# A change to a kernel

A Trainium2 kernel in raw Bass. Each change is traced through the code before it is run; then its result is given, and at the end why.

## The inputs

From the reference program:

~~~python
D_MODEL = 1024
BATCH = 1
SEQ = 2048
DEPTH = 1
CHUNK = 64
Q_BLOCK = 128
MLA_HEADS = 8
MLA_NOPE = 64
MLA_ROPE = 32
MLA_V = 64
MLA_Q_RANK = 256
MLA_KV_RANK = 128
ROPE_THETA = 10000.0
D_MLA = MLA_HEADS * MLA_V
HG_HEADS = 4
HG_DK = 128
HG_DV = 128
D_HG = HG_HEADS * HG_DV
D_MIX = D_MLA + D_HG
IN_SIZES = (MLA_Q_RANK, MLA_KV_RANK, MLA_ROPE, HG_HEADS * HG_DK, HG_HEADS * HG_DV, HG_HEADS * HG_DK, HG_HEADS * HG_DV)
IN_COLS = sum(IN_SIZES)
N_GROUPS = 4
EXPERTS_PER_GROUP = 8
N_EXPERTS = N_GROUPS * EXPERTS_PER_GROUP
TOP_K = 2
D_EXPERT = 512
MOE_BLOCK = 128
RMS_EPS = 1e-6
LN_EPS = 1e-5
ALPHA = (2.0 * DEPTH) ** 0.25
BETA = (8.0 * DEPTH) ** -0.25
kernel_name = "hybrid_mla_hgrn2_hiermoe_deepnorm"
~~~

The reference program's inputs, by name, type and shape:

~~~text
x: float32 [1, 2048, 1024]
positions: int32 [1, 2048]
w_in: float32 [1, 1024, 2464]
q_norm_g: float32 [1, 256]
w_uq: float32 [1, 256, 768]
kv_norm_g: float32 [1, 128]
w_ukv: float32 [1, 128, 1024]
mla_out_g: float32 [1, 512]
hg_lb_logits: float32 [2, 512]
hg_norm_g: float32 [1, 128]
w_out: float32 [1, 1024, 1024]
ln1_g: float32 [1, 1024]
ln1_b: float32 [1, 1024]
w_router_group: float32 [1, 1024, 4]
b_router_group: float32 [1, 4]
w_router_expert: float32 [1, 1024, 32]
b_router_expert: float32 [1, 32]
w1: float32 [1, 32, 1024, 512]
w3: float32 [1, 32, 1024, 512]
w2: float32 [1, 32, 512, 1024]
ln2_g: float32 [1, 1024]
ln2_b: float32 [1, 1024]
~~~

## The kernel

This version passes the check below. Parts that the changes do not touch are left out, as marked.

~~~python
from contextlib import ExitStack
import numpy as np
import concourse.bass as bass
from concourse import mybir
F32 = mybir.dt.float32
I32 = mybir.dt.int32
U32 = mybir.dt.uint32
F32R = mybir.dt.float32r
ALU = mybir.AluOpType
ACT = mybir.ActivationFunctionType
AX = mybir.AxisListType.X
P = 128
SEQ, DM = 2048, 1024
KT = DM // P
# ... lines 15 to 18 left out
NG, EPG = 4, 8
NE = NG * EPG
DE = 512
NT = SEQ // P
# ... lines 23 to 47 left out
LATE = 4
EARLY = (NT - LATE) // 2
CHOOSE, PLACE = 21, 16
# ... lines 51 to 56 left out
        self.op, self.cell, self.sem = op, cell, sem
# ... lines 58 to 64 left out
def since(eng, sem, count):
    if not isinstance(count, int) or count > 0:
        eng.wait_ge(sem, count)
# ... lines 68 to 121 left out
def phase_a(nc, t, d):
    with ExitStack() as ctx:
        sb = lambda name, shape, dt=F32: ctx.enter_context(nc.sbuf_tensor(name, shape, dt))
        sems = []
        def sem(name):
            sems.append(nc.alloc_semaphore(name))
            return sems[-1]
        psum = lambda name: ctx.enter_context(nc.psum_tensor(name, [P, 512], F32))
# ... lines 130 to 159 left out
        PAIR = ((B[0], B[1]), (U[0], U[1]))
# ... lines 161 to 187 left out
        with nc.Block() as block:
# ... lines 189 to 384 left out
            def _(act):
# ... lines 386 to 417 left out
                def span(m, last):
# ... lines 419 to 452 left out
                    for i in range(2):
                        act.wait_ge(k_turned, m * 2 + 1 + i)
                        nc.scalar.copy(kt[:, i], heads(U[2 + i])).then_inc(kt_ready, 1)
# ... lines 456 to 464 left out
                def raws(j):
                    first, second = PAIR[j % 2]
# ... lines 467 to 470 left out
                    for n in range(2):
                        b = first[:, n * SPAN:(n + 1) * SPAN]
                        nc.scalar.copy(raw(j, n), b).then_inc(c_raw, 1)
                        nc.scalar.square(csq[:, j % 2, n, :], b).then_inc(c_sq, 1)
                    act.wait_ge(c_done, 2 * j + 2)
                    nc.scalar.copy(raw(j, 2), second[:, 0:SPAN]).then_inc(c_raw, 1)
                    nc.scalar.square(csq[:, j % 2, 2, :], second[:, 0:SPAN]).then_inc(c_sq, 1)
                    nc.scalar.copy(t["krp"][:, j * SPAN:(j + 1) * SPAN], second[:, SPAN:2 * SPAN]).then_inc(kr_ready, 1)
# ... lines 479 to 500 left out
            def _(v):
                def x_part(l):
                    for n in range(2):
                        at = slice(n * (KT // 2), (n + 1) * (KT // 2))
                        v.wait_ge(xh_ready, l * 2 + 1 + n)
                        v.tensor_tensor(xl[0][:, at], xt[:, at], xh[0][:, at].bitcast(F32), ALU.subtract).then_inc(xl_ready, 1)
                def split_half(part, w, k, n):
                    v.wait_ge(w_hi, part * 2 + 1 + k // (KT // 2))
                    lo = wl[w][:, k:k + KT // 2, 0:n]
                    v.tensor_tensor(lo, lo.bitcast(F32), wh[w][:, k:k + KT // 2, 0:n].bitcast(F32), ALU.subtract).then_inc(w_lo, 1)
# ... lines 511 to 513 left out
                def split_c():
                    for k in range(0, KT, KT // 2):
# ... lines 516 to 519 left out
                        v.tensor_tensor(wh["f"][:, at, W_F:W_KR + P], wl["f"][:, at, shared].bitcast(F32), wh["f"][:, at, shared].bitcast(F32),
                                        ALU.subtract).then_inc(w_lo, 1)
                bounds = [0]
                def step(ins):
                    bounds[0] += 1
                    ins.then_inc(bound, 1)
                    v.wait_ge(bound, bounds[0])
# ... lines 527 to 545 left out
                def span(m, last):
# ... lines 547 to 575 left out
                    v.tensor_tensor(lmx[:, :, 1:NC + 1], b4[:, :, :, C - 1], b4[:, :, :, C // 2 - 1], ALU.subtract).then_inc(carry, 1)
# ... lines 577 to 584 left out
                    v.tensor_tensor(bc, bc, mid, ALU.subtract).then_inc(centred, 1)
# ... lines 586 to 718 left out
def phase_b(nc, t, d):
    with ExitStack() as ctx:
        sb = lambda name, shape, dt=F32: ctx.enter_context(nc.sbuf_tensor(name, shape, dt))
        t["spent"] = []
        def sem(name):
            t["spent"].append(nc.alloc_semaphore(name))
            return t["spent"][-1]
        psum = lambda name, n=512: ctx.enter_context(nc.psum_tensor(name, [P, n], F32))
# ... lines 727 to 749 left out
        exp_done = sem("exp_done"); turned = sem("turned"); t_hi = sem("t_hi"); t_lo = sem("t_lo"); weighed = sem("weighed")
# ... lines 751 to 765 left out
        with nc.Block() as block:
# ... lines 767 to 791 left out
            def _(pe):
# ... lines 793 to 850 left out
                def turn(u):
# ... lines 852 to 859 left out
                    ins.then_inc(turned, 1)
# ... lines 861 to 879 left out
                def fold(n):
                    pe.wait_ge(o_copied, n + 1)
                    for i in range(2):
                        ins = pe.matmul(O[n % 2][:, 2 * P + i * VD:2 * P + (i + 1) * VD], oT[:, n % 2, i * P:(i + 1) * P], t["stack"][:],
                                        start=True, stop=True)
                    ins.then_inc(o_folded, 1)
# ... lines 886 to 902 left out
            def _(act):
                for c in range(4):
                    act.wait_ge(folded, c + 1)
                    for x in range(2):
                        half = slice(64 - 64 * x, 128 - 64 * x)
                        nc.scalar.copy(kh[half, x, c * 512:(c + 1) * 512], S[c][half, :]).then_inc(rope_copied, 1)
                def copy(p):
                    kind, h, c = p
                    m, at = PREP_NO[p], slice(c * 512, (c + 1) * 512)
                    b = S[S_AT["prep", p] % 4]
                    act.wait_ge(prep, m + 1)
                    if kind == "q":
                        half, no = slice(h % 2 * 64, h % 2 * 64 + 64), chunk_no(p)
                        if no >= 2:
                            act.wait_ge(q_lo, no - 1)
                        nc.scalar.copy(qst[half, no % 2], b[half, :]).then_inc(q_copied, 1)
                    elif kind == "k":
                        for x in range(2):
                            half = slice(x * 64, x * 64 + 64)
                            nc.scalar.copy(kh[half, key_slot(h + x), at], b[half, :]).then_inc(k_copied, 1)
                    else:
                        for x in range(2):
                            nc.scalar.copy(vs[:, (h + x) % 3, 4 * c:4 * c + 4, 0:VD],
                                           b[:].rearrange("p (i x c) -> p x i c", i=4, x=2)[:, x]).then_inc(v_hi, 1)
                def round_q(p):
# ... lines 928 to 930 left out
                    nc.scalar.copy(qh[:, no % QRING], qst[:, no % 2]).then_inc(q_hi, 1)
                def exp(n, i, j):
                    w, tile = width(n, i, j), 2 * n + i
                    if j == 0:
                        act.wait_ge(nmx_ready, tile + 1)
                        if n >= 2:
                            act.wait_ge(turned, UNIT_AT[n - 1])
# ... lines 938 to 941 left out
                def cast(u):
                    act.wait_ge(turned, u + 1)
# ... lines 944 to 946 left out
                    nc.scalar.copy(ph[:, u % RING, 0:w], T[u % NTB][:, 0:w]).then_inc(t_hi, 1)
                def copy_o(n):
# ... lines 949 to 951 left out
                    nc.scalar.copy(oT[:, n % 2], O[n % 2][:, 0:2 * P]).then_inc(o_copied, 1)
# ... lines 953 to 977 left out
            def _(pool):
                for no in range(NQC):
                    pool.wait_ge(q_hi, no + 1)
                    nc.gpsimd.tensor_tensor(ql[:, no % QRING], qst[:, no % 2], qh[:, no % QRING].bitcast(F32), ALU.subtract).then_inc(q_lo, 1)
# ... lines 982 to 987 left out
            def _(v):
# ... lines 989 to 991 left out
                def rope_rest(c):
                    for x in range(2):
                        half, at = slice(64 - 64 * x, 128 - 64 * x), slice(c * 512, (c + 1) * 512)
                        v.wait_ge(rope_copied, 2 * c + 1 + x)
                        v.tensor_tensor(kl[half, x, at], S[c][half, :], kh[half, x, at].bitcast(F32), ALU.subtract).then_inc(rope_lo, 1)
# ... lines 997 to 1014 left out
                def split_k(p):
                    kind, h, c = p
                    at, b = slice(c * 512, (c + 1) * 512), S[S_AT["prep", p] % 4]
                    for x in range(2):
                        half = slice(x * 64, x * 64 + 64)
                        v.wait_ge(k_copied, K_AT[PREP_NO[p]] + 1 + x)
                        v.tensor_tensor(kl[half, key_slot(h + x), at], b[half, :], kh[half, key_slot(h + x), at].bitcast(F32),
                                        ALU.subtract).then_inc(k_lo, 1)
                def split_v(p):
# ... lines 1024 to 1026 left out
                    for x in range(2):
                        rows = vs[:, (h + x) % 3, 4 * c:4 * c + 4]
                        v.tensor_tensor(rows[:, :, VD:2 * VD], b[:].rearrange("p (i x c) -> p x i c", i=4, x=2)[:, x],
                                        rows[:, :, 0:VD].bitcast(F32), ALU.subtract).then_inc(v_lo, 1)
# ... lines 1031 to 1050 left out
                def rest(u):
                    w = len(pair_halves(*UNITS[u])) * P
                    v.wait_ge(t_hi, u + 1)
                    v.tensor_tensor(pl[:, u % RING, 0:w], T[u % NTB][:, 0:w], ph[:, u % RING, 0:w].bitcast(F32),
                                    ALU.subtract).then_inc(t_lo, 1)
# ... lines 1056 to 1061 left out
                def divide(n):
# ... lines 1063 to 1067 left out
                    v.tensor_tensor(a[:, n % 4], O[n % 2][:, 2 * P:2 * P + 2 * VD].rearrange("p (i c) -> p i c", i=2),
                                    rin[:, both].unsqueeze(2).broadcast_to([P, 2, VD]), ALU.mult).then_inc(a_ready, 1)
# ... lines 1070 to 1085 left out
def choose(v, go, t, s, pair, w):
    logits = t["lg"][:, pair, :]
# ... lines 1088 to 1108 left out
def ranked(v, go, t, s, ranks, w):
    for i in range(w):
        go(v.tensor_tensor(s["rk"][:, i], ranks[:, 0, i], t["carry"][:], ALU.add))
        go(v.tensor_tensor(t["carry"][:], ranks[:, 1, i], t["carry"][:], ALU.add))
def spots(v, go, t, s, pair, w):
    four = lambda a: a.unsqueeze(3).broadcast_to([P, 2, w, P])
    go(v.tensor_tensor(s["pr"][:], t["oh"][:, :, pair, :], s["rk"][:].unsqueeze(1).broadcast_to([P, 2, w, NE]), ALU.mult))
# ... lines 1116 to 1122 left out
    go(v.tensor_copy(t["q"][:, :, pair], s["qq"][:]))
    go(v.tensor_tensor(t["at_row"][:, :, pair, :], t["rows"][:, R_BLOCK:R_BLOCK + P].unsqueeze(1).unsqueeze(1).broadcast_to([P, 2, w, P]),
                       four(s["sl"][:]), ALU.is_equal))
    go(v.tensor_tensor(t["at_tok"][:, :, pair, :], t["at_row"][:, :, pair, :].bitcast(F32),
                       t["token"][:, pair].unsqueeze(1).unsqueeze(3).broadcast_to([P, 2, w, P]), ALU.mult))
def route_scratch(sb, w):
    return {n: sb(f"r{w}_{n}", [P] + shape) for n, shape in (
        ("gmax", [w]), ("geq", [w, NG]), ("ix", [w]), ("eq", [w, NE]), ("e1", [w, NE]), ("e2", [w, NE]), ("m1", [w]), ("m2", [w]), ("both", [w, NE]),
        ("rk", [w, NE]), ("pr", [2, w, NE]), ("sl", [2, w]), ("qq", [2, w]), ("ranks", [2, w, NE]))}
class Chain:
    def __init__(self, eng, sem, base):
        self.eng, self.sem, self.base, self.n = eng, sem, base, 0
# ... lines 1135 to 1138 left out
def phase_c(nc, t, d):
    with ExitStack() as ctx:
        sb = lambda name, shape, dt=F32: ctx.enter_context(nc.sbuf_tensor(name, shape, dt))
        sem = lambda name: ctx.enter_context(nc.semaphore(name))
        psum = lambda name, n=512: ctx.enter_context(nc.psum_tensor(name, [P, n], F32))
        wr, rb, ga = (t[n] for n in ("wr", "rb", "ga"))
        g1 = sb("g1", [P, DM]); b1 = sb("b1", [P, DM])
        c_loaded = sem("c_loaded")
# ... lines 1147 to 1153 left out
        an = sb("an", [P, 2, 512])
        ah = sb("anT_hi", [P, 2, 4, P], F32R); al = sb("anT_lo", [P, 2, 4, P], F32R)
        hp = sb("hp", [P, 2, DM])
        st = sb("st", [P, 2, 2, 6])
# ... lines 1158 to 1164 stand in the diff
        L = psum("cL")
        r_loaded = sem("r_loaded"); x_loaded = sem("xc_loaded")
# ... lines 1167 to 1173 stand in the diff
        hd = d["h"].rearrange("(s i p) n -> s i p n", p=P, i=2)
        STEPS = NT // 2
        held = sem("hold_c")
        rs = route_scratch(sb, 2)
        r_consts = sem("route_consts"); routed = sem("route_steps"); cleared = sem("carry_cleared"); counted = sem("pair_counted")
        GROUP = CHOOSE + PLACE
        pair_at = lambda p: slice(2 * p, 2 * p + 2) if isinstance(p, int) else bass.ds(2 * p, 2)
# ... lines 1181 to 1184 left out
        def rows_of(m):
            return t["rts_first"] if isinstance(m, int) and m == 0 else rts
        def words(n):
            if n < 4:
                return t["wo_raw"][:, n]
            return hp[:, n - 4] if n < 6 else hT[:, n - 6].rearrange("p k n -> p (k n)")
        def steps(eng, step):
            step(0, True, False)
            step(1, False, False)
            with eng.Fori(2, STEPS - 1) as m:
                step(m, False, False)
            step(STEPS - 1, False, True)
        with nc.Block() as block:
            @block.sync
            def _(sp):
# ... lines 1200 to 1205 left out
                for name, src in (("wr", d["w_router"].rearrange("(k p) n -> p k n", p=P)), ("rb", d["b_router"].broadcast_to([P, NG + NE]))):
                    sp.dma_start(t[name][:], src).then_inc(c_loaded, 16)
                sp.dma_start(xs[:], xd[0]).then_inc(x_loaded, 16)
                sp.dma_start(g1[:], d["ln1_g"].broadcast_to([P, DM])).then_inc(g_loaded, 16)
                sp.dma_start(b1[:], d["ln1_b"].broadcast_to([P, DM])).then_inc(g_loaded, 16)
                for name in ("rows", "before", "token"):
                    sp.dma_start(t[name][:], d[name]).then_inc(r_consts, 16)
                def step(m, last):
                    if not last and (not isinstance(m, int) or m > 0):
                        sp.wait_ge(rl_ready, m * 2 + 2)
                        sp.dma_start(rts[:], rT[:, :, bass.ds((m + 1) * 2 * P, 2 * P)]).then_inc(r_loaded, 16)
                    if not last:
                        sp.wait_ge(a_norm, m * 2 + 2)
                        sp.dma_start(ap[:], ad[m + 1]).then_inc(a_loaded, 16)
                    for i in range(2):
                        if i == 1 and not last:
                            sp.wait_ge(res, m * 4 + 4)
                            sp.dma_start(xs[:], xd[m + 1]).then_inc(x_loaded, 16)
                        sp.wait_ge(h_ready, m * 2 + 1 + i)
                        sp.dma_start(hd[m, i], hp[:, i]).then_inc(stored[i], 16)
                        sp.dma_start(zd[m, i], hp[:, i]).then_inc(stored[i], 16)
                step(0, False)
                with sp.Fori(1, STEPS - 1) as m:
                    step(m, False)
                step(STEPS - 1, True)
                for i in range(2):
                    sp.wait_ge(stored[i], 32 * STEPS)
            @block.tensor
            def _(pe):
                def share(m, i, part):
                    if part == 1 and (not isinstance(m, int) or m > 0):
                        pe.wait_ge(res, m * 4 + 2 * i - 2)
                    opening = i == 0 and part == 1 and isinstance(m, int) and m == 0
                    if i == 0 and part == 0 and isinstance(m, int) and m == 0:
# ... lines 1240 to 1243 left out
                    for half in range(2):
                        at = slice(half * 512, (half + 1) * 512)
# ... lines 1246 to 1259 left out
                def turn_a(m, i):
                    pe.wait_ge(a_norm, m * 2 + i + 1)
                    if i > 0 or not isinstance(m, int) or m > 0:
                        pe.wait_ge(ah_ready, m * 2 + i)
                        pe.wait_ge(al_ready, m * 2 + i)
                    for k in range(4):
                        ins = pe.transpose(A[0][:, k * P:(k + 1) * P], an[:, i, k * P:(k + 1) * P], t["ident"][:])
# ... lines 1267 to 1285 stand in the diff
                    pe.matmul(L[:, 64:64 + 2 * NE], t["before"][:], both, start=True, stop=True)
                    pe.matmul(L[:, 64 + 2 * NE:64 + 4 * NE], t["ones"][:], both, start=True, stop=True).then_inc(counted, 1)
                def begin():
                    share(0, 0, 1)
                    share(0, 1, 1)
                    turn_a(0, 0)
                    turn_a(0, 1)
# ... lines 1293 to 1319 stand in the diff
                    if isinstance(m, int) and m == 0:
                        act.wait_ge(t["rts_first_loaded"], 16)
                    else:
# ... lines 1323 to 1332 stand in the diff
                            act.wait_ge(a_sum, m * 2 + i)
                        act.wait_ge(a_loaded, m * 16 + 16)
                        nc.scalar.activation(an[:, i, :], ap[:, i, :], ACT.Square,
                                             accum_out=ass[:, i:i + 1]).then_inc(a_sum, 1)
                    act.wait_ge(a_sum, m * 2 + 2)
                    if not first:
                        act.wait_ge(a_rs, m)
                    nc.scalar.activation(ars[:], ass[:], ACT.Sqrt, scale=1.0 / 512, bias=t["cols"][:, C_REPS:C_REPS + 1]).then_inc(a_root, 1)
                def norm_a(m, first):
                    act.wait_ge(a_rs, m + 1)
                    for i in range(2):
                        if not first:
                            act.wait_ge(a_turned, m * 2)
                        nc.scalar.activation(an[:, i, :], ap[:, i, :], ACT.Copy, scale=ars[:, i:i + 1]).then_inc(a_norm, 1)
                def step(m, first, last):
                    for i in range(2):
                        act.wait_ge(a_turned, m * 2 + 1 + i)
                        if not first:
                            act.wait_ge(mixed, m * 2 + i - 1)
                        nc.scalar.copy(ah[:, i], A[0][:].rearrange("p (k n) -> p k n", k=4)).then_inc(ah_ready, 1)
                    if not last:
                        measure_a(m + 1, False)
                    for i in range(2):
                        act.wait_ge(aggr, m * 2 + 1 + i)
                        if not first:
# ... lines 1358 to 1369 stand in the diff
                        split_r(0, 1)
                        measure_a(0, True)
                        norm_a(0, True)
                        act.wait_ge(ga_loaded, 16)
                    act.wait_ge(w_loaded[n], 16)
                    if k < 4:
                        nc.scalar.activation(wh[:, k], words(n), ACT.Copy, scale=ga[:, k:k + 1]).then_inc(wh_ready, 1)
# ... lines 1377 to 1383 stand in the diff
                with pool.Fori(0, STEPS) as m:
                    for i in range(2):
                        pool.wait_ge(h_steps, m * 4 + 2 * i + 2)
                        nc.gpsimd.tensor_tensor(hp[:, i], hp[:, i], b1[:], ALU.add).then_inc(h_ready, 1)
            @block.vector
# ... lines 1389 to 1400 stand in the diff
                def split_a(m, i):
                    v.wait_ge(ah_ready, m * 2 + i + 1)
                    v.tensor_tensor(al[:, i], A[0][:].rearrange("p (k n) -> p k n", k=4), ah[:, i].bitcast(F32),
                                    ALU.subtract).then_inc(al_ready, 1)
                def invert(m):
                    v.wait_ge(a_root, m + 1)
                    v.reciprocal(ars[:], ars[:]).then_inc(a_rs, 1)
                def step(m, first, last):
                    split_a(m, 0)
# ... lines 1410 to 1415 stand in the diff
                        v.wait_ge(mixed, m * 2 + 1 + i)
                        v.wait_ge(x_loaded, m * 16 + 16)
                        if not first:
                            v.wait_ge(stored[i], m * 32)
                            v.wait_ge(h_turned, m * 4 + 2 * i - 2)
                        for half in range(2):
                            sl = slice(half * 512, (half + 1) * 512)
# ... lines 1423 to 1434 left out
                        v.tensor_scalar(hp[:, i], hp[:, i], mv[:, i, 0:1], rstd[:, i:i + 1], ALU.subtract, ALU.mult).then_inc(h_steps, 1)
                        v.wait_ge(h_steps, m * 4 + 2 * i + 1)
                        if first and i == 0:
                            v.wait_ge(g_loaded, 32)
                        v.tensor_tensor(hp[:, i], hp[:, i], g1[:], ALU.mult).then_inc(h_steps, 1)
                        if i == 0 and not first:
# ... lines 1441 to 1447 stand in the diff
                                spots(v, go, t, rs, pair_at(m - 2), 2)
# ... lines 1449 to 1459 stand in the diff
                        split_r(0, 1)
                        invert(0)
                        v.wait_ge(ga_loaded, 16)
                    v.wait_ge(wh_ready, n + 1)
                    if k < 4:
                        v.scalar_tensor_tensor(wl[:, k], words(n), ga[:, k:k + 1], wh[:, k].bitcast(F32),
                                               ALU.mult, ALU.subtract).then_inc(wl_ready, 1)
                    else:
# ... lines 1468 to 1482 stand in the diff
        sem = lambda name: ctx.enter_context(nc.semaphore(name))
        rows = t["rows"]
        s = route_scratch(sb, LATE)
        gexp, ee = sb("d_exps", [P, NT, NG]), sb("ee", [P, NT])
        pgrp = sb("pgrp", [P, NT]); den = sb("den", [P, NT]); scaled = sb("d_gates", [P, 2, NT])
        nblk = sb("nblk", [P, NE]); over = sb("d_over", [P, 2, NT]); bend = sb("bend", [P, NE]); bbeg = sb("bbeg", [P, NE])
        where = sb("where", [P, 2, NT, NE]); bb = sb("bb", [P, 2, NT])
        at_blk = sb("at_blk", [P, 2, NT, NBP], F32R); at_gate = sb("at_gate", [P, 2, NT, 2, NBP], F32R)
        scaled_hi = sb("d_gates_hi", [P, 2, NT], F32R); scaled_lo = sb("d_gates_lo", [P, 2, NT])
        past = sb("past", [P, NE]); full = sb("full", [P, 1]); tails = sb("tails", [P, NRP])
        order = sb("order", [P, NRP + 3]); packed = sb("packed", [P, NRP])
        pad = sb("d_pad", [P, NBP]); away = sb("d_away", [P, NBP])
        rk = ctx.enter_context(nc.psum_tensor("dW", [P, 2, LATE, NE], F32))
        tk = ctx.enter_context(nc.psum_tensor("dT", [P, 512], F32))
        sh = ctx.enter_context(nc.psum_tensor("dS", [P, 512], F32))
        xr = ctx.enter_context(nc.psum_tensor("dX", [P, 512], F32))
        listed = sem("d_listed"); copied = sem("residual_copied"); steps = sem("dve_d_steps"); exps = sem("d_exps_done"); ranks = sem("d_ranks")
        tokens = sem("d_tokens"); gates = sem("d_shares")
        idx_ready, gathered = t["idx_ready"], t["gathered"]
        late = slice(NT - LATE, NT)
        at = {}
        nc.clear_and_free_semaphores(t["spent"])
        with nc.Block() as block:
            @block.vector
            def _(v):
                go = Chain(v, steps, 0)
                def step(ins, name=None):
                    go(ins)
                    if name:
                        at[name] = go.n
                rest = slice(NBP, 2 * NRP)
# ... lines 1514 to 1517 left out
                v.wait_ge(ranks, 1)
# ... lines 1519 to 1522 left out
                step(v.tensor_tensor_scan(bend[:], t["ones"][:, 0:NE], nblk[:], 0.0, ALU.mult, ALU.add))
                step(v.tensor_tensor(bbeg[:], bend[:], nblk[:], ALU.subtract))
                spots(v, go, t, s, late, LATE)
                every = lambda a: a.unsqueeze(1).unsqueeze(1).broadcast_to([P, 2, NT, NE])
# ... lines 1527 to 1586 left out
            def _(pe):
# ... lines 1588 to 1590 left out
                pe.matmul(rk[:, 1].rearrange("p n e -> p (n e)"), t["ones"][:], b, start=True, stop=True).then_inc(ranks, 1)
# ... lines 1592 to 1605 left out
            def _(pool):
                pool.wait_ge(idx_ready, 1)
                Hold("add", t["cell"], t["hold_e"])(nc.gpsimd, 0)
                nc.gpsimd.indirect_dma_start(out=t["xg"][:, 0], out_offset=None, in_=d["h"],
                                             in_offset=bass.IndirectOffsetOnAxis(ap=t["idx"][:, 0:1], axis=0)).then_inc(gathered, 16)
            @block.sync
            def _(sp):
                for name, k in (("w1", KT), ("w3", KT), ("w2", DE // P)):
                    src = d[name][0]
                    with sp.Fori(0, 1) as zero:
                        sp.dma_start(t[name + "_raw"][:, bass.ds(zero + k, k)].bitcast(F32), src).then_inc(t[name + "_loaded"], 16)
                sp.dma_start(d["z"][SEQ:SEQ + P], d["h"][0:P]).then_inc(copied, 16)
                sp.wait_ge(copied, 16)
def phase_e(nc, t, d):
    with ExitStack() as ctx:
        sb = lambda name, shape, dt=F32: ctx.enter_context(nc.sbuf_tensor(name, shape, dt))
        sem = lambda name: ctx.enter_context(nc.semaphore(name))
        psum = lambda name, n=512: ctx.enter_context(nc.psum_tensor(name, [P, n], F32))
# ... lines 1624 to 1678 left out
        def cell(eng, name, r):
# ... lines 1680 to 1703 left out
        with nc.Block() as block:
            @block.sync
            def _(sp):
                def load(w, e, side):
                    sp.dma_start(w.words(side).bitcast(F32), w.src[bass.ds(e, 1)].rearrange("o p k n -> p (o k) n")).then_inc(w.loaded[side], 16)
# ... lines 1709 to 1721 left out
                for name, src in (("g2", "ln2_g"), ("b2", "ln2_b")):
                    sp.dma_start(t[name][:], d[src].broadcast_to([P, DM])).then_inc(t["ln2_loaded"], 16)
# ... lines 1724 to 1733 left out
            def _(pool):
                hold = Hold("add", t["cell"], held)
                def hold_tail(before):
                    pool.wait_ge(t_held, before)
                    nc.gpsimd.tensor_tensor(t["cell"][:, 5:6], t["cell"][:, 4:5], t["cell"][:, 4:5], ALU.add).then_inc(t_held, 1)
                def gather(r, side, before):
# ... lines 1740 to 1745 left out
                    nc.gpsimd.indirect_dma_start(out=xg[:, side], out_offset=None, in_=d["h"],
                                                 in_offset=bass.IndirectOffsetOnAxis(ap=idx[:, 2 * side:2 * side + 1], axis=0)).then_inc(gathered, 16)
                def gather_tail(r, side, lo, scattered):
# ... lines 1749 to 1751 left out
                    nc.gpsimd.indirect_dma_start(out=xgt[:], out_offset=None, in_=d["h"],
                                                 in_offset=bass.IndirectOffsetOnAxis(ap=idx[0:TAIL, 2 * side + 1:2 * side + 2], axis=0)).then_inc(t_gathered, 16)
# ... lines 1754 to 1778 left out
                nc.gpsimd.indirect_dma_start(out=yt, out_offset=None, in_=d["h"],
                                             in_offset=bass.IndirectOffsetOnAxis(ap=idx[0:TAIL, 1:2], axis=0)).then_inc(t_stored, 16)
# ... lines 1781 to 1793 left out
            def _(pe):
# ... lines 1795 to 1818 left out
                def first(r, tails):
# ... lines 1820 to 1871 left out
                def second_tail(r, lo, turned, hi=w2.hi):
                    low = rest(w2, r)
                    pe.wait_ge(xl_ready, turned)
# ... lines 1875 to 1889 left out
                def turn_up_tail(lo, turned):
                    pe.wait_ge(t_sum, summed(lo, "up"))
                    pe.wait_ge(xs_lo, turned + 1)
# ... lines 1893 to 1917 left out
            def _(act):
                def x_part(r):
                    for n in range(2):
                        act.wait_ge(x_turned, r * 2 + 1 + n)
                        nc.scalar.copy(xh[:, 4 * n:4 * n + 4, :], four(X[n][:])).then_inc(xh_ready, 1)
                def split_hi(w, r, side, free, count):
# ... lines 1924 to 1926 left out
                    for half in range(2):
                        at = slice(half * (w.k // 2), (half + 1) * (w.k // 2))
                        nc.scalar.copy(w.hi[:, at], w.words(side)[:, at].bitcast(F32)).then_inc(w.hi_ready if half else w.hi_half, 1)
                def split_first(r, side, half):
# ... lines 1931 to 1935 left out
                    nc.scalar.copy(w1.hi[:, at], w1.words(side)[:, at].bitcast(F32)).then_inc(w1.hi_ready if half else w1.hi_half, 1)
                def x_tail(lo):
                    act.wait_ge(t_turned, lo + 2)
                    act.wait_ge(t_h, lo * len(H_DONE) + 1)
                    nc.scalar.copy(xs[:, :, 0:TAIL], eight(Z[:])).then_inc(xs_hi, 1)
# ... lines 1941 to 1946 left out
                def y_tail(lo):
# ... lines 1948 to 1950 left out
                    nc.scalar.copy(yt[:, 512:], X[1][TAIL:P, :]).then_inc(t_y_low, 1)
                def u_part(r):
# ... lines 1953 to 1955 left out
                    nc.scalar.copy(uh, four(U[:])).then_inc(uh_ready, 1)
                def u_tail(lo):
                    act.wait_ge(t_up_turned, lo + 2)
                    act.wait_ge(t_y, lo + 1)
                    nc.scalar.copy(us[:, :, 0:TAIL], four(Z[:, 0:K2 * TAIL])).then_inc(us_hi, 1)
                def h_tail(lo):
                    act.wait_ge(t_h, h_done(lo, "h1"))
                    act.wait_ge(t_up_turned, lo + 1)
                    nc.scalar.copy(upt[:], H1[TAIL:P, :]).then_inc(t_low, 1)
# ... lines 1965 to 1967 left out
                    nc.scalar.copy(gpt[:], H3[TAIL:P, :]).then_inc(t_low, 1)
# ... lines 1969 to 1990 left out
                def close(side):
# ... lines 1992 to 1994 left out
                    for half in range(2):
                        at = slice(half * (K2 // 2), (half + 1) * (K2 // 2))
                        nc.scalar.copy(last_hi[:, at], w2.words(side)[:, at].bitcast(F32)).then_inc(w2.hi_ready if half else w2.hi_half, 1)
# ... lines 1998 to 2005 left out
            def _(v):
# ... lines 2007 to 2009 left out
                def x_part(r):
                    for n in range(2):
                        v.wait_ge(xh_ready, r * 2 + 1 + n)
                        v.tensor_tensor(xl[:, 4 * n:4 * n + 4, :], four(X[n][:]), xh[:, 4 * n:4 * n + 4, :].bitcast(F32),
                                        ALU.subtract).then_inc(xl_ready, 1)
                def split_lo(w, r, side):
                    for half in range(2):
                        at = slice(half * (w.k // 2), (half + 1) * (w.k // 2))
                        v.wait_ge(w.hi_ready if half else w.hi_half, r + 1)
                        v.tensor_tensor(w.words(side)[:, at], w.words(side)[:, at].bitcast(F32), w.hi[:, at].bitcast(F32),
                                        ALU.subtract).then_inc(w.lo_ready if half else w.lo_half, 1)
                def x_tail(lo):
                    v.wait_ge(xs_hi, lo + 2)
                    v.tensor_tensor(xs[:, :, TAIL:P], eight(Z[:]), xs[:, :, 0:TAIL].bitcast(F32), ALU.subtract).then_inc(xs_lo, 1)
                def y_part(r, lo):
# ... lines 2025 to 2028 left out
                    v.tensor_scalar(sidx[:], t["home"][:].rearrange("p (a n) -> p a n", a=2)[:, :, bass.ds(r, 1)], 0.0, None, ALU.add).then_inc(home_ready, 1)
# ... lines 2030 to 2037 left out
                def u_part(r):
                    v.wait_ge(uh_ready, r + 1)
                    v.tensor_tensor(ul, four(U[:]), uh.bitcast(F32), ALU.subtract).then_inc(ul_ready, 1)
                def u_tail(lo):
                    v.wait_ge(us_hi, lo + 2)
                    v.tensor_tensor(us[:, :, TAIL:P], four(Z[:, 0:K2 * TAIL]), us[:, :, 0:TAIL].bitcast(F32), ALU.subtract).then_inc(us_lo, 1)
                def gate(r):
# ... lines 2045 to 2047 left out
                    v.tensor_scalar(gcol[:], t["share"][:, bass.ds(r, 1)], 1.0, None, ALU.mult).then_inc(gate_ready, 1)
                def h_tail(r, lo):
                    v.wait_ge(t_sum, lo * len(SUM) + 1)
                    v.tensor_scalar(gcolt[:], t["share"][0:TAIL, bass.ds(NRP + r, 1)], 1.0, None, ALU.mult).then_inc(t_sum, 1)
# ... lines 2052 to 2086 left out
                def close(side):
                    for half in range(2):
                        at = slice(half * (K2 // 2), (half + 1) * (K2 // 2))
                        v.wait_ge(w2.hi_ready if half else w2.hi_half, last + 1)
                        v.tensor_tensor(w2.words(side)[:, at], w2.words(side)[:, at].bitcast(F32), last_hi[:, at].bitcast(F32),
                                        ALU.subtract).then_inc(w2.lo_ready if half else w2.lo_half, 1)
# ... lines 2093 to 2100 left out
def phase_f(nc, t, d):
    with ExitStack() as ctx:
        sb = lambda name, shape, dt=F32: ctx.enter_context(nc.sbuf_tensor(name, shape, dt))
        sem = lambda name: ctx.enter_context(nc.semaphore(name))
# ... lines 2105 to 2116 left out
        with nc.Block() as block:
# ... lines 2118 to 2132 left out
            def _(act):
# ... lines 2134 to 2150 left out
                nc.scalar.copy(gp[:], g2[:]).then_inc(gain_ready, 1)
# ... lines 2152 to 2166 left out
            def _(v):
                hold = Hold("memset", t["cell"], held_v)
                def moment(i):
                    mean, less = mv[:, i, 0:1], mv[:, i, 1:2]
                    v.wait_ge(sums, i + 1)
                    v.scalar_tensor_tensor(less, mean, mean, s2[:, i:i + 1], ALU.mult, ALU.subtract).then_inc(spread, 1)
# ... lines 2173 to 2207 left out
def build(nc, d):
    with ExitStack() as ctx:
# ... lines 2210 to 2218 left out
        t["w_in_loaded"] = [ctx.enter_context(nc.semaphore(f"w_in_loaded{i}")) for i in range(len(W_PARTS) + 2)]
        t["x_loaded"] = ctx.enter_context(nc.semaphore("x_loaded"))
        t["rts_first_loaded"] = ctx.enter_context(nc.semaphore("rts_first_loaded"))
# ... lines 2222 to 2302 left out
~~~

## The check

Each version is built for the chip and then run in the instruction-level simulator with its race detector on. The run must end, and the outputs must be finite and agree with the reference within bounds. A version can fail by a data race, a semaphore race, a deadlock, NaN or inf, wrong values, a read of memory that it has not written, or a refusal by the build. The simulator fills memory that was never written with NaN and refuses most reads of bytes that still belong to an earlier tile. The race detector takes semaphore waits and drains, with what follows from them, as order. Queue order serves between TensorE's matmuls and transposes, except in the row-tile case below; on another engine it does not order a compute instruction's write after an earlier compute instruction's read, whatever the distance. It also counts as data races, when nothing orders them, two engines on one PSUM bank and 32-partition quadrant, reads included; two matmuls from different row tiles of one tiling mode into one bank and quadrant; and two Pool instructions in which different Q7 cores both read or both write the same 16 partitions, the cores being counted from each operand's start partition. A wait on an engine's compute instruction covers its earlier compute instructions. Most reads of SBUF or PSUM bytes last written under another tensor's name are refused, padding included.

## Change 1, to the kernel above

~~~diff
--- before.py
+++ after.py
@@ -1158,7 +1158,10 @@
         mv = sb("mv", [P, 2, 2])
         sd = sb("sd", [P, 2])
         rstd = sb("rstd", [P, 2])
-        hT = sb("hT", [P, 2, KT, P])
+        with ExitStack() as staging:
+            hT = staging.enter_context(nc.sbuf_tensor("hT", [P, 2, KT, P], F32))
+        hTh = sb("hT_hi", [P, KT, 2, P], F32R); hTl = sb("hT_lo", [P, KT, 2, P], F32R)
+        ws = sb("wr_split", [P, KT, P], F32R); lgT = sb("lg_turned", [P, 2 * P])
         A = [psum(f"cA{i}") for i in range(1)]
         M = [psum(f"cM{i}") for i in range(4)]
         H = [psum(f"cH{i}") for i in range(2)]
@@ -1167,7 +1170,8 @@
         a_loaded = sem("a_loaded"); g_loaded = sem("ln1_loaded"); a_sum = sem("a_sum"); a_root = sem("a_root"); a_rs = sem("a_rs"); a_norm = sem("a_norm"); a_turned = sem("a_turned"); ah_ready = sem("ah_ready"); al_ready = sem("al_ready"); rh_ready = sem("rh_ready"); rl_ready = sem("rl_ready"); wh_ready = sem("wh_ready"); wl_ready = sem("wl_ready")
         mixed = sem("mixed"); res = sem("res"); stats = sem("stats"); aggr = sem("aggr"); root = sem("root"); rstd_ready = sem("rstd_ready")
         normed = sem("normed"); h_steps = sem("h_steps"); h_ready = sem("h_ready"); stored = [sem("h_stored0"), sem("h_stored1")]
-        h_turned = sem("h_turned"); hT_dve = sem("hT_dve"); hT_act = sem("hT_act"); l_done = sem("l_done"); l_ready = sem("l_ready")
+        h_turned = sem("h_turned"); hT_lo = sem("hT_lo_ready"); hT_hi = sem("hT_hi_ready"); l_done = sem("l_done"); l_ready = sem("l_ready")
+        l_out = sem("l_out"); l_folded = sem("l_folded"); ws_cleared = sem("ws_cleared"); ws_hi = sem("ws_hi_ready"); ws_lo = sem("ws_lo_ready")
         rT = d["rT"].rearrange("(h p) n -> p h n", p=P)
         xd = d["x"][0].rearrange("(s i p) n -> s p i n", p=P, i=2)
         ad = d["a"].rearrange("(s i p) n -> s p i n", p=P, i=2)
@@ -1267,19 +1271,27 @@
                     ins.then_inc(a_turned, 1)
                 def route(n, i):
                     pe.wait_ge(h_ready, n + 1)
-                    pe.wait_ge(hT_dve, n)
-                    pe.wait_ge(hT_act, n)
+                    since(pe, hT_lo, n * 2)
                     for half in range(2):
                         for k in range(4):
                             ins = pe.transpose(H[half][:, k * P:(k + 1) * P], hp[:, i, (4 * half + k) * P:(4 * half + k + 1) * P], t["ident"][:])
                         ins.then_inc(h_turned, 1)
-                def logits(n, i):
-                    pe.wait_ge(hT_dve, n + 1)
-                    pe.wait_ge(hT_act, n + 1)
-                    pe.wait_ge(l_ready, n + 1)
+                def logits(p):
+                    pe.wait_ge(hT_lo, p * 4 + 4)
+                    if not isinstance(p, int) or p > 0:
+                        pe.wait_ge(l_ready, p)
+                        pe.wait_ge(routed, (p - 1) * GROUP + CHOOSE)
                     for k in range(KT):
-                        ins = pe.matmul(L[:, 0:NG + NE], hT[:, i, k, :], wr[:, k, :], start=(k == 0), stop=(k == KT - 1))
+                        pair = lambda x: x[:, k].rearrange("p i n -> p (i n)")
+                        pe.matmul(L[:, 0:2 * P], ws[:, k, :], pair(hTh), start=(k == 0), stop=False)
+                        ins = pe.matmul(L[:, 0:2 * P], ws[:, k, :], pair(hTl), start=False, stop=(k == KT - 1))
                     ins.then_inc(l_done, 1)
+                def fold(p):
+                    pe.wait_ge(l_out, p + 1)
+                    for i in range(2):
+                        ins = pe.matmul(L[:, 256 + i * (NG + NE):256 + (i + 1) * (NG + NE)], lgT[:, i * P:(i + 1) * P],
+                                        t["stack"][:, 0:NG + NE], start=True, stop=True)
+                    ins.then_inc(l_folded, 1)
                 def ranks(p):
                     pe.wait_ge(routed, p * GROUP + CHOOSE - 1)
                     both = rs["both"][:].rearrange("p n e -> p (n e)")
@@ -1293,27 +1305,29 @@
                     share(0, 0, 0)
                     share(0, 1, 0)
                     route(0, 0)
-                def step(m, first):
+                def step(m):
                     turn_a(m, 0)
+                    if not isinstance(m, int) or m > 1:
+                        fold(m - 2)
                     project(m, 0)
-                    if not first:
-                        logits(m * 2 - 2, 0)
-                        route(m * 2 - 1, 1)
-                        if not isinstance(m, int) or m > 1:
-                            ranks(m - 2)
+                    route(m * 2 - 1, 1)
+                    if not isinstance(m, int) or m > 1:
+                        ranks(m - 2)
                     project(m, 1)
-                    if not first:
-                        logits(m * 2 - 1, 1)
+                    if isinstance(m, int):
+                        pe.wait_ge(ws_lo, 1)
+                    logits(m - 1)
                     route(m * 2, 0)
                 begin()
-                pe.wait_ge(c_loaded, 2 * 16)
-                step(1, False)
+                step(1)
                 pe.wait_ge(r_consts, 3 * 16)
                 with pe.Fori(2, STEPS) as m:
-                    step(m, False)
-                logits(NT - 2, 0)
+                    step(m)
+                fold(STEPS - 2)
                 route(NT - 1, 1)
-                logits(NT - 1, 1)
+                pe.wait_ge(hT_lo, NT * 2)
+                logits(STEPS - 1)
+                fold(STEPS - 1)
             @block.scalar
             def _(act):
                 def split_r(m, i):
@@ -1323,10 +1337,16 @@
                         act.wait_ge(r_loaded, m * 16)
                         act.wait_ge(mixed, m * 2 + i - 1)
                     nc.scalar.copy(rh[:, i], rows_of(m)[:, :, i * P:(i + 1) * P]).then_inc(rh_ready, 1)
-                def turned(n, i):
-                    act.wait_ge(h_turned, 2 * n + 2)
-                    act.wait_ge(l_done, n)
-                    nc.scalar.copy(hT[:, i, 4:8, :], H[1][:].rearrange("p (k n) -> p k n", k=4)).then_inc(hT_act, 1)
+                def turned(n, i, pairs):
+                    if pairs is not None:
+                        act.wait_ge(l_done, pairs)
+                    for half in range(2):
+                        act.wait_ge(h_turned, 2 * n + 1 + half)
+                        nc.scalar.copy(hTh[:, 4 * half:4 * half + 4, i, :], H[half][:].rearrange("p (k n) -> p k n", k=4)).then_inc(hT_hi, 1)
+                def out(p):
+                    act.wait_ge(l_done, p + 1)
+                    since(act, l_folded, p)
+                    nc.scalar.copy(lgT[:], L[:, 0:2 * P]).then_inc(l_out, 1)
                 def measure_a(m, first):
                     for i in range(2):
                         if not first or i > 0:
@@ -1358,12 +1378,19 @@
                             act.wait_ge(rstd_ready, m * 2)
                         nc.scalar.activation(sd[:, i:i + 1], mv[:, i, 1:2], ACT.Sqrt, bias=t["cols"][:, C_LEPS:C_LEPS + 1]).then_inc(root, 1)
                         if i == 0 and not first:
-                            turned(m * 2 - 1, 1)
+                            turned(m * 2 - 1, 1, None)
                         if not last:
                             split_r(m + 1, i)
                             if i == 0:
                                 norm_a(m + 1, False)
-                    turned(m * 2, 0)
+                    if first:
+                        act.wait_ge(c_loaded, 2 * 16)
+                        act.wait_ge(ws_cleared, 1)
+                        nc.scalar.copy(ws[:, :, 0:NG + NE], wr[:]).then_inc(ws_hi, 1)
+                        turned(m * 2, 0, None)
+                    else:
+                        out(m - 1)
+                        turned(m * 2, 0, m)
                 split_r(0, 0)
                 for n, k in enumerate(W_ORDER):
                     if n == 4:
@@ -1377,7 +1404,8 @@
                     else:
                         nc.scalar.copy(wh[:, k], words(n)).then_inc(wh_ready, 1)
                 steps(act, step)
-                turned(NT - 1, 1)
+                turned(NT - 1, 1, None)
+                out(STEPS - 1)
             @block.gpsimd
             def _(pool):
                 pool.wait_ge(g_loaded, 32)
@@ -1389,12 +1417,15 @@
             def _(v):
                 hold = Hold("memset", t["cell"], held)
                 def turned(n, i):
-                    v.wait_ge(h_turned, 2 * n + 1)
-                    v.wait_ge(l_done, n)
-                    v.tensor_copy(hT[:, i, 0:4, :], H[0][:].rearrange("p (k n) -> p k n", k=4)).then_inc(hT_dve, 1)
-                def logged(n):
-                    v.wait_ge(l_done, n + 1)
-                    v.tensor_tensor(t["lg"][:, bass.ds(n, 1), :], L[:, 0:NG + NE].unsqueeze(1), rb[:].unsqueeze(1), ALU.add).then_inc(l_ready, 1)
+                    for half in range(2):
+                        at = slice(4 * half, 4 * half + 4)
+                        v.wait_ge(hT_hi, 2 * n + 1 + half)
+                        v.tensor_tensor(hTl[:, at, i, :], H[half][:].rearrange("p (k n) -> p k n", k=4), hTh[:, at, i, :].bitcast(F32),
+                                        ALU.subtract).then_inc(hT_lo, 1)
+                def logged(p):
+                    v.wait_ge(l_folded, p + 1)
+                    v.tensor_tensor(t["lg"][:, pair_at(p), :], L[:, 256:256 + 2 * (NG + NE)].rearrange("p (i n) -> p i n", i=2),
+                                    rb[:].unsqueeze(1).broadcast_to([P, 2, NG + NE]), ALU.add).then_inc(l_ready, 1)
                 def split_r(m, i):
                     v.wait_ge(rh_ready, m * 2 + i + 1)
                     v.tensor_tensor(rl[:, i], rows_of(m)[:, :, i * P:(i + 1) * P], rh[:, i].bitcast(F32), ALU.subtract).then_inc(rl_ready, 1)
@@ -1410,6 +1441,8 @@
                     split_a(m, 1)
                     go = None
                     if not isinstance(m, int) or m > 1:
+                        logged(m - 2)
+                        v.wait_ge(l_ready, m - 1)
                         go = Chain(v, routed, (m - 2) * GROUP)
                         choose(v, go, t, rs, pair_at(m - 2), 2)
                     for i in range(2):
@@ -1441,7 +1474,6 @@
                             if go is not None:
                                 v.wait_ge(counted, m - 1)
                                 go(v.tensor_copy(rs["ranks"][:], L[:, 64:64 + 4 * NE].rearrange("p (a n e) -> p a n e", a=2, n=2)))
-                            logged(m * 2 - 2)
                             turned(m * 2 - 1, 1)
                             if go is not None:
                                 ranked(v, go, t, rs, rs["ranks"], 2)
@@ -1449,11 +1481,12 @@
                                 assert go.n == GROUP
                         if not last:
                             split_r(m + 1, i)
-                    if not first:
-                        logged(m * 2 - 1)
+                    if first:
+                        v.wait_ge(ws_hi, 1)
+                        v.tensor_tensor(ws[:, :, 64:64 + NG + NE], wr[:], ws[:, :, 0:NG + NE].bitcast(F32), ALU.subtract).then_inc(ws_lo, 1)
                     turned(m * 2, 0)
                 v.memset(t["carry"][:], 0.0).then_inc(cleared, 1)
-                v.memset(t["cell"][:, 1:2], 0.0).then_inc(l_ready, 1)
+                v.memset(ws[:].bitcast(F32), 0.0).then_inc(ws_cleared, 1)
                 split_r(0, 0)
                 for n, k in enumerate(W_ORDER):
                     if n == 4:
@@ -1468,15 +1501,14 @@
                         v.tensor_tensor(wl[:, k], words(n), wh[:, k].bitcast(F32), ALU.subtract).then_inc(wl_ready, 1)
                 v.wait_ge(cleared, 1)
                 step(0, True, False)
-                v.wait_ge(c_loaded, 2 * 16)
                 step(1, False, False)
                 v.wait_ge(r_consts, 3 * 16)
                 with v.Fori(2, STEPS - 1) as m:
                     step(m, False, False)
                 step(STEPS - 1, False, True)
-                logged(NT - 2)
+                logged(STEPS - 2)
                 turned(NT - 1, 1)
-                logged(NT - 1)
+                logged(STEPS - 1)
 def phase_d(nc, t, d):
     with ExitStack() as ctx:
         sb = lambda name, shape, dt=F32: ctx.enter_context(nc.sbuf_tensor(name, shape, dt))
~~~

### Trace

1. The hunks in the diff's order.
 - Buffers: `hT` is allocated inside a `staging` stack that closes at once. New are `hTh`, `hTl` [P, 8, 2, 128], `ws` [P, 8, 128] and `lgT` [P, 256].
 - Semaphores: `hT_dve`/`hT_act` become `hT_lo`/`hT_hi`. New are `l_out`, `l_folded`, `ws_cleared`, `ws_hi`, `ws_lo`.
 - TensorE: `route` waits on `hT_lo`. `logits(p)` handles a pair of tiles into `L[:, 0:256]` and gains a wait on `routed`. `fold(p)` writes `L[:, 256:328]`. `step` and the tail are reordered.
 - ScalarE: `turned` rounds both halves into `hTh`, `out(p)` copies `L` to `lgT`, and the first step fills `ws`. The tail gets `out(STEPS - 1)`.
 - VectorE: `turned` writes `hTl`, `logged(p)` handles a pair and moves before `choose`. `ws` is cleared and its low half written. The tail logs two pairs.

2. Who owns the bytes of `hT` after the stack closes? `hT` takes 2*8*128*4 = 8192 bytes, and `hTh` has the same size, so it can fall on the same bytes. `words(6)` and `words(7)` still read `hT` during the weight split. The first `hTh` write is ACT's `turned(0, 0, None)`, behind `h_turned` >= 1. That needs PE's `route(0, 0)`, then `h_ready`, then `h_steps` from VectorE, which comes after all of VectorE's `words(n)` reads. ACT's own reads go into `wh`, on which the `wl_ready` reads wait before that. The overlay closes. Both `i` halves of `hTh` and `hTl` are written under their own names before `logits(0)`, which waits for `hT_lo` >= 4.

3. Is `ws` complete when PE first reads it? `v.memset(ws[:].bitcast(F32), 0.0)` gives `ws_cleared`. ACT waits on that and on `c_loaded` >= 32, writes columns 0:36 and gives `ws_hi`. VectorE waits on `ws_hi`, writes 64:100 and gives `ws_lo`. PE's `step(1)` waits `ws_lo` >= 1 ahead of `logits(0)`. VectorE's reads of `wr` and `rb` follow `c_loaded` through `ws_hi`, so the removed wait is replaced.

4. Are `hTh` and `hTl` overwritten too early? `turned(2m, 0, m)` waits `l_done` >= m, so `logits(m-1)` has read the old pair. `turned(2m-1, 1, None)` has no such wait, but step m-1 on ACT already waited `l_done` >= m-1, which covers `logits(m-2)`, the last reader of that half. At m=1 nothing has been read. VectorE's low writes follow `hT_hi`, which carries the same order.

5. Do two engines meet on the H banks? VectorE reads `H[half]` after ACT's `hT_hi` for that half. `route(n)` waits `hT_lo` >= 2n before PE rewrites either bank. The two halves lie in separate banks. No conflict.

6. Do engines meet on bank `L`? `logits(p)` writes 0:256, `ranks` writes 64:192 and `fold` writes 256:328.
 - `logits(p)` waits `l_ready` >= p, so `logged(p-1)` has finished reading. Its `hT_lo` wait covers the copy of ranks p-1.
 - `out(p)` waits `l_done` >= p+1. Next on `L` in PE's order is `fold(p)`, which waits `l_out` >= p+1.
 - `ranks(p)` waits `routed` >= p*GROUP+20, later than `logged(p)`, because VectorE waits `l_ready` before `choose`.
 - A `first_mm` clears only bits, not data, as the Trainium skill's PSUM page states, and each matmul group is finished before the next opens.
 In the middle of the run the bank is ordered. `lgT` is guarded by `l_folded` >= p.

7. Does the steady order move? Take m=3. PE: `turn_a(3,0)`, `fold(1)` on `l_out` >= 2, which ACT gave at the end of its step 2, after `logits(1)`. Then come `route(5,1)`, `ranks(1)` and `logits(2)`. `logits(2)` waits `hT_lo` >= 12, which is tiles 0..5 at two each; VectorE gives the last in `turned(5, 1)` inside step 3, after the `routed` copy. It also waits `l_ready` >= 2 from `logged(1)`, and `routed` >= 1*37+21 = 58. VectorE's group for pair 1 begins at 37 and the last step of its `choose` makes 58. All are reachable.

8. What does the numbering of `routed` come to? `CHOOSE, PLACE = 21, 16`, so GROUP = 37. VectorE opens `Chain(v, routed, (m - 2) * GROUP)` at m >= 2, and `assert go.n == GROUP` fixes 37 steps a group. PE's `ranks(p)` waits for CHOOSE-1 = 20 steps, and the copy of the ranks is number 22, one past the wait in `logits`.

9. How do the last trips run? NT=16, so STEPS=8. VectorE does `step(0)`, `step(1)`, the loop m=2..6, then `step(7)`. Groups are placed for pairs 0..5, so `routed` ends at 6*37 = 222. The tail after `step(STEPS - 1, False, True)` is `logged(6)`, `turned(15, 1)`, `logged(7)`; none increments `routed`. Pairs 6 and 7 are the late tiles, handled in `phase_d` with another semaphore, `steps`.
 PE in the loop at m=7 calls `logits(6)`: `routed` >= 5*37+21 = 206, reachable. The tail then calls `fold(6)`, `route(15, 1)`, waits `hT_lo` >= 32 (16 tiles times 2, reachable), and calls `logits(STEPS - 1)` with p=7. That waits `l_ready` >= 7, which `logged(6)` gives, and then `pe.wait_ge(routed, (7 - 1) * 37 + 21)`, i.e. 243.

10. Can anything lift `routed` from 222 to 243? The semaphore is local to `phase_c`, and its printed incrementer is the Chain, whose six groups are all there are. PE stays at the wait. `l_done` stays at 7, so ACT's `out(7)` waits for `l_done` >= 8 for ever, and VectorE's `logged(7)` waits for `l_folded` >= 8. The block never ends. This does not depend on the schedule.

11. What could come earlier? Growth in SBUF is 8 KiB + 4 KiB + 1 KiB = 13 KiB with `hT` overlaid; the total cannot be formed from the printed lines. PSUM has 1+4+2+1 = 8 banks as before. `logits` writes 256 fp32 columns, half a bank. The operands are legal: ScalarE and VectorE read PSUM with one PSUM input each, and GpSimd touches none of it.

12. Weighing: the overlay and the shared bank `L` look ordered on all trips traced. The tail's wait for 243 against a final count of 222 is certain on every schedule. The forecast is a hang in `phase_c` at the last pair's logits, with a small remainder for a refusal over space.

Verdict before the run: it deadlocks (chance of passing: 3 in 100).

### Result

The version deadlocked.

~~~text
DeadlockException: Deadlock detected!
simulate(): machine quiescent with 41 timeline(s) still parked — deadlock:
  core 0 I-14620: parked on SemWait { wait: SyncWait { sync_type: semaphore, id: 197, ant_name: Some("route_steps"), wait_mode: sem_ge_imm, wait_value: Some(243), wait_reg: None }, receive_overhead_ns: 29 }
  core 0 I
~~~

## Trying a fix

Steps 9 and 10 found it: the message's `route_steps` is `routed`, and 243 is PE's wait in the tail's `logits(STEPS - 1)`, above the final 222. The list of parked timelines is cut. A repair must omit this wait where no `ranks(p - 1)` is issued.

~~~diff
--- before.py
+++ after.py
@@ -1281,5 +1281,6 @@
                     if not isinstance(p, int) or p > 0:
                         pe.wait_ge(l_ready, p)
-                        pe.wait_ge(routed, (p - 1) * GROUP + CHOOSE)
+                        if not isinstance(p, int):
+                            pe.wait_ge(routed, (p - 1) * GROUP + CHOOSE)
                     for k in range(KT):
                         pair = lambda x: x[:, k].rearrange("p i n -> p (i n)")
~~~

Only the loop's calls, p = 1 to 6, keep the wait, at most 206, which VectorE reaches. In the tail, `l_ready` >= 7 comes from `logged(6)`, after the copy for `ranks(5)`, so bank `L` stays ordered. Then `out(7)`, `fold(7)` and `logged(7)` can follow in turn. No space or count is added. The remaining risk is a fault later in the run that the deadlock hid, such as numerical disagreement; it looks small. Chance of passing: 88 in 100.

The patched version passed the check.

The run confirms that the tail needs no `routed` wait; it was on the simulator, not a chip. The patch cures the fault and gives up nothing: `l_ready` >= 7 already follows `logged(6)`, which stands after the copy of the ranks of pair 5. "A repair must omit this wait" is too strong. A tail target of 206 in the same line is also reachable and would mend it.

## Why change 1 failed

A wait for at least a count can end only if the increments on its semaphore ever reach that count. Before the change `logits` had no wait on `routed`: it wrote `L[:, 0:NG + NE]`, clear of the columns 64:192 that `ranks` fills, and `l_ready` kept it behind VectorE's reads of the bank. The only printed waits of TensorE on `routed` stood in `ranks(p)`, which is never called for the late pairs.

The counts come from the code and do not depend on timing. A chip would hang too (not run): the Trainium skill's hang-debugging page lists unsatisfiable semaphore waits as a cause of hangs.

The trace in hindsight. The forecast was right, and steps 9 and 10 decided it; both hold. Step 8 takes the ranks copy as number 22 with the body of `choose` left out; the printed constants support it, and the length of each group rests on the assert. The run reached the simulator, so the build accepted the space that step 11 left open and the operands that it called legal. The orders on `L`, the H banks and the `hT` overlay in steps 2 to 6 are supported by the patched version, which keeps those lines except for the `routed` wait in the tail's `logits(STEPS - 1)`.

To carry over. When a wait's target is computed from a trip index and a helper is also called from a loop's tail, compare the target at the last index with the total that the incrementing engine ever reaches; here the last two pairs are never counted on that semaphore.
